# A change to a kernel

A Trainium2 kernel in raw Bass. Each change is traced through the code before it is run; then its result is given, and at the end why.

## The inputs

From the reference program:

~~~python
D_MODEL = 1024
BATCH = 1
SEQ = 512
DEPTH = 1
MIX_WIDTH = D_MODEL
ATTN_WIDTH = D_MODEL // 2
GDN_WIDTH = MIX_WIDTH - ATTN_WIDTH
DIFF_HEAD_DIM = 128
DIFF_QK_DIM = DIFF_HEAD_DIM // 2
DIFF_HEADS = ATTN_WIDTH // DIFF_HEAD_DIM
ATTN_BLOCK = 128
GDN_HEAD_DIM = 128
GDN_HEADS = GDN_WIDTH // GDN_HEAD_DIM
CONV_WIDTH = 4
GDN_CHUNK = 64
IN_COLS = 3 * ATTN_WIDTH + 4 * GDN_WIDTH + 2 * GDN_HEADS
N_KEYS = 128
N_EXPERTS = N_KEYS * N_KEYS
PEER_HEADS = 8
PEER_TOPK = 16
PEER_KEY_DIM = 256
PEER_HALF = PEER_KEY_DIM // 2
PEER_BLOCK = 128
MOD_CHUNKS = 6
NORM_EPS = 1e-6
NEG_INF = -1e30
kernel_name = "hymba_diffattn_gdn_peer_layer"
_drawn_inputs = setup_inputs
def setup_inputs(seed: int = 0) -> dict:
    key = jax.random.key(seed)
    ks = jax.random.split(key, 24)
    D = D_MODEL
    def nrm(k, shape, scale):
        return jax.random.normal(k, shape, jnp.float32) * scale
    dt = jnp.exp(jax.random.uniform(ks[10], (DEPTH, GDN_HEADS), jnp.float32,
                                    minval=math.log(1e-3), maxval=math.log(1e-1)))
    return {
        "x": nrm(ks[0], (BATCH, SEQ, D), 1.0),
        "c": nrm(ks[1], (BATCH, D), 1.0),
        "w_mod": nrm(ks[2], (DEPTH, D, MOD_CHUNKS * D), 0.5 * D ** -0.5),
        "b_mod": nrm(ks[3], (DEPTH, MOD_CHUNKS * D), 0.01),
        "pre_mix_gain": 1.0 + nrm(ks[4], (DEPTH, D), 0.02),
        "post_mix_gain": 1.0 + nrm(ks[5], (DEPTH, D), 0.02),
        "pre_ffn_gain": 1.0 + nrm(ks[6], (DEPTH, D), 0.02),
        "post_ffn_gain": 1.0 + nrm(ks[7], (DEPTH, D), 0.02),
        "w_in": nrm(ks[8], (DEPTH, D, IN_COLS), D ** -0.5),
        "conv_w": nrm(ks[9], (DEPTH, CONV_WIDTH, 3 * GDN_WIDTH), CONV_WIDTH ** -0.5),
        "a_log": jnp.log(jax.random.uniform(ks[11], (DEPTH, GDN_HEADS), jnp.float32,
                                             minval=1.0, maxval=16.0)),
        "dt_bias": dt + jnp.log(-jnp.expm1(-dt)),
        "lambda_q1": nrm(ks[12], (DEPTH, DIFF_QK_DIM), 0.1),
        "lambda_k1": nrm(ks[13], (DEPTH, DIFF_QK_DIM), 0.1),
        "lambda_q2": nrm(ks[14], (DEPTH, DIFF_QK_DIM), 0.1),
        "lambda_k2": nrm(ks[15], (DEPTH, DIFF_QK_DIM), 0.1),
        "attn_norm_gain": 1.0 + nrm(ks[16], (DEPTH, DIFF_HEAD_DIM), 0.02),
        "gdn_norm_gain": 1.0 + nrm(ks[17], (DEPTH, GDN_HEAD_DIM), 0.02),
        "w_out": nrm(ks[18], (DEPTH, MIX_WIDTH, D), MIX_WIDTH ** -0.5),
        "w_query": nrm(ks[19], (DEPTH, D, PEER_HEADS * PEER_KEY_DIM), D ** -0.5),
        "sub_keys": nrm(ks[20], (DEPTH, PEER_HEADS, 2, N_KEYS, PEER_HALF), PEER_HALF ** -0.5),
        "expert_down": nrm(ks[21], (DEPTH, N_EXPERTS, D), D ** -0.5),
        "expert_up": nrm(ks[22], (DEPTH, N_EXPERTS, D), D ** -0.5),
    }
def setup_inputs(seed=0):
    import zlib
    import numpy as np
    out = dict(_drawn_inputs(seed))
    spreads = {}
    factors = {'post_ffn_gain': 8.0, 'lambda_q2': 4.591, 'gdn_norm_gain': 3.018}
    for name, (base, spread) in spreads.items():
        noise = np.random.default_rng([zlib.crc32(name.encode()), seed]).standard_normal(out[name].shape)
        drawn = base * np.exp(spread * noise) if base else spread * noise
        out[name] = __import__('jax').numpy.asarray(drawn.astype(out[name].dtype))
    for name, factor in factors.items():
        out[name] = (out[name] * factor).astype(out[name].dtype)
    return out
~~~

## The kernel

This version passes the check below. Parts that the changes do not touch are left out, as marked.

~~~python
import math
from contextlib import ExitStack
import concourse.bass as bass
from concourse import mybir
F32 = mybir.dt.float32
F32R = mybir.dt.float32r
BF16 = mybir.dt.bfloat16
I32 = mybir.dt.int32
U32 = mybir.dt.uint32
ALU = mybir.AluOpType
ACT = mybir.ActivationFunctionType
AX_X = mybir.AxisListType.X
# ... lines 13 to 16 left out
NB = SEQ // P
H = 4
# ... lines 19 to 22 left out
CJ = 64
# ... lines 24 to 31 left out
T_VA, T_Z, T_KQ, T_GDN, T_OUT, T_QUERY = 0, 4, 8, 16, 28, 36
# ... lines 33 to 58 left out
GDN_ORDER = (4, 5, 6, 7, 0, 1, 2, 3, 8, 9, 10, 11)
# ... lines 60 to 64 left out
def build(nc, x, c, mod_tiles, mod_bias_col, gain_cols, in_tiles,
# ... lines 66 to 71 left out
    with ExitStack() as ctx:
        def sem(name):
            return ctx.enter_context(nc.semaphore(name))
# ... lines 75 to 88 left out
        small = at("small", [P, 64], F32)
# ... lines 90 to 121 left out
        Tm = at("Tm", [P, NB, 512], F32)
        TT = at("TT", [P, NB, 512], F32)
        PM = at("PM", [P, NB, 512], F32)
# ... lines 125 to 150 left out
        LT = at("LT", [P, NB, 512], F32, acts)
        LM = at("LM", [P, NB, 512], F32)
        QKT = at("QKT", [P, NB, 512], F32)
        wT = at("wT", [P, NB, 512], F32)
        egT = at("egT", [P, NB, 512], F32, cursor[0] - NB * 512 * 4)
        carried = vbeta[:, 0, :]
        E = vbeta
        v_copy = {10: state, 11: vnew}
        def out_weights(n):
            if n % 4 >= 2:
                return ((whi_x, wlo_x), (whi_y, wlo_y))[n % 4 - 2]
            return (whi[:, n % SPLIT, :].rearrange("p (a n) -> p a n", a=2),
                    wlo[:, n % SPLIT, :].rearrange("p (a n) -> p a n", a=2))
        def o_hi(k):
            return act_hi[:, k, :] if k < 4 else act_lo[:, k - 4, :]
# ... lines 166 to 171 stand in the diff
            return ap.rearrange("p (h n) -> p h n", h=H)
        conv_w = mrow[:, 0:48].rearrange("p (n j) -> p n j", n=12)
        hgain = mrow[:, 48:50]
        lam_in = mrow[:, 304:560]
        lam = mrow[:, 560:564]
        eps_t = small[:, 0:1]
        ssq = small[:, 4:8]
        rstd = small[:, 8:12]
# ... lines 180 to 189 stand in the diff
        CEXP_STEPS = (2, 3, 5, 6)
        SUMS_AT = 10
        ROW_BANK = (3, 4, 5, 2)
        GRAM_BANK = (6, 0, 3, 4)
        T1_BANK = (5, 2, 3, 4)
        def g16(i):
            return gsm[:, 16 * i:16 * i + 16]
        g_last = gsm[:, 144:160]
        sums = gsm[:, 216:264]
        cum, cum_last, k_sums, q_sums = (gsm[:, 216 + 16 * i:232 + 16 * i] for i in range(4))
        o_ms = gsm[:, 176:208]
# ... lines 201 to 204 left out
        bank = [ctx.enter_context(nc.psum_tensor(f"bank{i}", [P, 512], F32)) for i in range(8)]
# ... lines 206 to 253 left out
        tokcol = small[:, 60:64]
# ... lines 255 to 257 left out
        s_used = sem("split_used")
# ... lines 259 to 301 left out
        s_mx = sem("attn_max")
# ... lines 303 to 305 left out
        s_ptc = sem("attn_transposed_copied")
        s_av = sem("attn_values")
        s_oa = sem("attn_out_copied")
        s_gcol2 = sem("gdn_log_columns")
        s_row = sem("gdn_decay_rows")
        s_du = [sem("gdn_decay_args"), sem("gdn_decay_args_transposed")]
        s_de = sem("gdn_decay_exp")
        s_kg = sem("gdn_grams")
        s_tc = sem("inv_T_transpose_copied")
        s_tm = sem("inv_T_updated")
        s_tr = sem("inv_T_transposed")
        s_t0 = sem("inv_first_T")
# ... lines 318 to 323 stand in the diff
        s_td = sem("inv_T_ready")
        s_uw = sem("gdn_uw")
        s_uwc = sem("gdn_uw_copied")
        s_t1 = sem("inv_first_T_transposed")
        s_qg = sem("q_decayed")
        s_car = sem("scan_state_decayed")
        s_osq = sem("gdn_head_squares")
        s_asq = sem("attn_head_squares_then_roots")
        s_ams = sem("attn_mean_squares_then_inverse_roots")
        s_ona = sem("attn_heads_normed")
        s_wS = sem("scan_wS")
        s_vn = sem("scan_vnew")
# ... lines 336 to 393 left out
        def _(sp):
# ... lines 395 to 422 left out
            for n in range(T_KQ, T_OUT):
                for m in range(4 * n - 16, min(4 * n - 12, 40)):
                    load_mod(m)
                load_raw(n, in_tiles[n if n < T_GDN else T_GDN + GDN_ORDER[n - T_GDN]])
            for n in range(4):
                load_raw(T_OUT + n, out_tiles[n])
# ... lines 429 to 432 left out
            for n in range(4, 8):
                load_raw(T_OUT + n, out_tiles[n])
# ... lines 435 to 449 left out
            def down_tiles(t0, count):
                with sp.Fori(0, count // 4) as i:
                    for j in range(4):
                        t = i * 4 + (t0 + j)
# ... lines 454 to 493 left out
            for b in FINISH:
                for half in range(2):
                    if b == FINISH[-1] or half == 0:
                        sp.wait_ge(s_yo[b], half + 1)
                    if b == FINISH[-1]:
                        w = slice(half * 512, (half + 1) * 512)
                        dq(out[b][:, w], yo[:, b, w]).then_inc(s_out, 16)
                    elif half == 0:
                        dq(out[b], yo[:, b, :]).then_inc(s_out, 16)
            sp.wait_ge(s_out, 16 * (NB + 1))
        @block.gpsimd
        def _(pool):
            g = nc.gpsimd
# ... lines 507 to 512 stand in the diff
                   allow_small_or_imprecise_dtypes=True)
            g.iota(iota16[:], pattern=[[1, TOPK]], base=0, channel_multiplier=0,
                   allow_small_or_imprecise_dtypes=True)
            g.iota(iotaN[:], pattern=[[1, P]], base=0, channel_multiplier=0,
                   allow_small_or_imprecise_dtypes=True)
            g.iota(tokcol, pattern=[[P, NB]], base=0, channel_multiplier=1,
                   allow_small_or_imprecise_dtypes=True)
            g.drain()
            g.affine_select(out=ident[:], in_=ident[:], compare_op=ALU.not_equal, fill=1.0, base=0,
                            pattern=[[-1, P]], channel_multiplier=1).then_inc(s_pool, 1)
            def lo(n, j):
                pool.wait_ge(s_hi, n + 1)
                g.tensor_tensor(wlo[:, j % SPLIT, :], raw[:, j % RAW, :],
                                whi[:, j % SPLIT, :].bitcast(F32), ALU.subtract).then_inc(s_lo, 1)
            def lows(t0, t1):
                with pool.Fori(0, (t1 - t0) // RAW) as i:
                    for j in range(RAW):
                        lo(i * RAW + (t0 + j), t0 + j)
            def by_head(ap):
                return ap.rearrange("p (h n) -> p h n", h=H)
            pool.wait_ge(s_lo, T_KQ)
# ... lines 534 to 539 stand in the diff
                q = qkvT[:, 0:H, t * P:(t + 1) * P]
                last = g.tensor_tensor(q, q, by_head(egT[:, t, :]), ALU.mult)
            last.then_inc(s_qg, 1)
            for n in range(T_OUT, T_OUT + 2):
                lo(n, n)
            pool.wait_ge(s_uw, NB)
            for c in range(NCH - 1):
                pool.wait_ge(s_st, c + 1)
                g.tensor_tensor(by_head(carried), by_head(state[:]),
                                g_last[:, 4 * c:4 * c + 4].unsqueeze(2).to_broadcast([P, H, P]),
                                ALU.mult).then_inc(s_car, 1)
            for n in range(T_OUT + 2, T_QUERY):
                pool.wait_ge(s_hi, n + 1)
                h, l = out_weights(n)
                g.tensor_tensor(l[:], raw[:, n % RAW, :].rearrange("p (a n) -> p a n", a=2),
                                h[:].bitcast(F32), ALU.subtract).then_inc(s_lo, 1)
            lows(T_QUERY, T_DOWN)
            for n in range(T_DOWN, T_DOWN + POOL_DOWN):
                pool.wait_ge(s_hi, n + 1)
                g.tensor_tensor(wlo4[:, n % WSLOT, :], raw[:, n % RAW, :],
                                whi4[:, n % WSLOT, :].bitcast(F32), ALU.subtract).then_inc(s_lo, 1)
# ... lines 561 to 604 left out
        def _(act):
            sc = nc.scalar
            def hi(n):
                raw_wait(act, n)
                if n >= T_DOWN:
                    sc.copy(whi4[:, n % WSLOT, :], raw[:, n % RAW, :]).then_inc(s_hi, 1)
                    return
                if n >= SPLIT:
                    act.wait_ge(s_used, n - SPLIT + 1)
                sc.copy(whi[:, n % SPLIT, :], raw[:, n % RAW, :]).then_inc(s_hi, 1)
# ... lines 615 to 629 left out
            def x_copied(k):
                act.wait_ge(s_xT, k + 1)
                sc.copy(qkvT[:, k, :], bank[k][:]).then_inc(s_xcp, 1)
            def h_made(k):
# ... lines 634 to 643 left out
                sc.copy(act_hi[:, k, :], wk[:, k % 4, :]).then_inc(s_hhi, 1)
# ... lines 645 to 654 left out
            sc.copy(baw_hi[:], baw[:]).then_inc(s_bas, 1)
# ... lines 656 to 664 left out
            def shifted(half, buf):
                for k in range(KD + 1):
# ... lines 667 to 674 left out
                    if k >= 1:
# ... lines 676 to 679 left out
                        sc.copy(act_hi[:, k - 1, :], buf[:, (k - 1) % 4, :]).then_inc(s_hhi, 1)
            hi(T_KQ)
            act.wait_ge(s_used, T_KQ - 1)
            for b in range(NB):
                sc.copy(va[:, b, :], bank[b][:]).then_inc(s_nat, 1)
            hi(T_KQ + 1)
            act.wait_ge(s_used, T_KQ)
            for b in range(NB):
                sc.activation(zs[:, b, :], bank[4 + b][:], ACT.Silu).then_inc(s_nat, 1)
            def kq_copy(n):
                act.wait_ge(s_used, n + 1)
# ... lines 691 to 706 left out
            def exps(i):
                act.wait_ge(s_mx, i + 1)
                n = (i % NB + 1) * P
                for m in range(2):
                    last = sc.activation(pr[:, i % 2, m, 0:n], pr[:, i % 2, m, 0:n], ACT.Exp,
                                         bias=asm[:, i % 2, 2 + m:3 + m],
                                         accum_out=asm[:, i % 2, 4 + m:5 + m])
                last.then_inc(s_ex, 1)
            def copy_t(i):
# ... lines 716 to 719 left out
                sc.copy(pT[:, i % 2, 0:n], bank[6][:, 0:n]).then_inc(s_ptc, 1)
            for s in range(T_OUT - SLOT0):
# ... lines 722 to 725 left out
                if s == H * NB:
                    act.wait_ge(s_used, T_OUT - 1)
                    sc.copy(v_copy[10][:], bank[T_OUT % 2][:]).then_inc(s_vc, 1)
                    act.wait_ge(s_oa, SUMS_AT + 1)
                    sc.activation(k_sums, k_sums, ACT.Ln, bias=eps_t).then_inc(s_l2r, 1)
                    act.wait_ge(s_l2, 1)
                    sc.activation(q_sums, bank[2][:, 0:16], ACT.Ln, bias=eps_t).then_inc(s_l2r, 1)
                if s < H * NB:
                    exps(s)
                if 1 <= s <= H * NB:
                    copy_t(s - 1)
                if s in (10, 14):
                    g = (s - 10) // 4
                    c0 = GDN_ORDER[4 * g]
                    act.wait_ge(s_conv, 4 * g + 4)
                    sc.activation(qkvT[:, c0:c0 + 4, :], qkvT[:, c0:c0 + 4, :],
# ... lines 742 to 747 stand in the diff
            act.wait_ge(s_gcol2, 1)
            sc.activation(g16(G_BEXP), g16(G_B), ACT.Exp)
            sc.activation(g16(G_DEC), g16(G_DEC), ACT.Exp)
            sc.activation(g_last, cum_last, ACT.Exp)
            for t in range(NB):
                act.wait_ge(s_du[0], t + 1)
                sc.activation(E[:, t, :], E[:, t, :], ACT.Exp).then_inc(s_de, 1)
            act.wait_ge(s_used, T_OUT)
            sc.copy(v_copy[11][:], bank[(T_OUT - 1) % 2][:]).then_inc(s_vc, 1)
            def first_t(t):
                act.wait_ge(s_t1, t + 1)
                sc.copy(Tm[:, t, :], bank[T1_BANK[t]][:]).then_inc(s_td, 1)
# ... lines 760 to 767 left out
                last = sc.activation(qkvT[:, 8 + h, :], qkvT[:, 8 + h, :], ACT.Silu)
                if h == H - 1:
                    last.then_inc(s_silu, 1)
            def head_squares(b, g0, junk):
                for g in range(g0, g0 + H):
                    last = sc.activation(junk[:, b, (g % H) * HD:(g % H + 1) * HD],
                                         onat[:, b, g * HD:(g + 1) * HD], ACT.Square,
                                         accum_out=o_ms[:, 8 * b + g:8 * b + g + 1])
                return last
            for n in range(6 * NB):
                t = n % NB
                act.wait_ge(s_pp, n + 1)
# ... lines 780 to 786 stand in the diff
                    first_t(n + 2)
                if n in CEXP_STEPS:
                    c_exps(CEXP_STEPS.index(n))
                if n == VK_STEPS[0]:
                    hi(T_OUT + 1)
                if n in V_STEPS:
                    silu_v(V_STEPS.index(n))
                if n in ASQ_STEPS:
                    b = ASQ_STEPS.index(n)
                    act.wait_ge(s_oa, H * NB)
                    last = head_squares(b, 0, vbeta)
                    if b == NB - 1:
                        last.then_inc(s_asq, 1)
                if n == VK_STEPS[0] + 2:
                    act.wait_ge(s_ams, 1)
                    sc.activation(heads(0), heads(0), ACT.Sqrt).then_inc(s_asq, 1)
                if 2 <= n < 5 * NB + 2:
                    m = n - 2
                    act.wait_ge(s_tr, m + 1)
                    sc.copy(TT[:, m % NB, :], bank[4 + m % 2][:]).then_inc(s_tc, 1)
            for t in range(NB):
# ... lines 808 to 810 left out
                sc.copy(u[:, t, :], bank[2 * (t % 2)][:])
                sc.copy(wT[:, t, :], bank[2 * (t % 2) + 1][:]).then_inc(s_uwc, 1)
            def gate_copy(g):
                act.wait_ge(s_gsp, g + 1)
                for half in range(2):
                    last = sc.copy((gate_m, gate_f)[g][:, half * 512:(half + 1) * 512],
# ... lines 817 to 825 left out
            for c in range(NCH):
                act.wait_ge(s_qkv, c + 1)
                sc.copy(onat[:, c, 512:1024], bank[2 + c % 2][:]).then_inc(s_oc, 1)
# ... lines 829 to 831 left out
                head_squares(c, H, TT).then_inc(s_osq, 1)
# ... lines 833 to 837 left out
            def out_hi(n):
                raw_wait(act, n)
                if n >= T_OUT + 4:
                    act.wait_ge(s_used, n - 3)
                sc.copy(out_weights(n)[0][:], raw[:, n % RAW, :].rearrange("p (a n) -> p a n", a=2)
                        ).then_inc(s_hi, 1)
            out_hi(T_OUT + 2)
            out_hi(T_OUT + 3)
            for k in range(4, KD):
                o_rounded(k)
                if k % 2 == 0:
                    out_hi(T_OUT + 2 + k // 2)
# ... lines 850 to 853 left out
            out_hi(T_OUT + 6)
            out_hi(T_OUT + 7)
# ... lines 856 to 863 left out
            for b in range(NB):
                if b < NB - 1:
                    act.wait_ge(s_yb, b + 1)
                else:
                    act.wait_ge(s_used, T_QUERY)
# ... lines 869 to 882 left out
            def scores_copied(n):
                act.wait_ge(s_qs, n + 1)
                sc.copy(S[:, :, n, :], bank[4 + n % 2][:].rearrange("p (b n) -> p b n", b=NB)
                        ).then_inc(s_S, 1)
            for n in range(16):
                act.wait_ge(s_used, T_QUERY + n + 1)
                if n >= 2:
                    act.wait_ge(s_qs, n - 1)
                sc.copy(qTs[:, n % 2, :], bank[n % 4][:]).then_inc(s_qT, 1)
# ... lines 892 to 897 left out
            def hi_of_down(i, j, t0):
                n = T_DOWN + 3 + t0 + j
                act.wait_ge(s_raw[n % RAW], i * 16 + 16 * (n // RAW + 1))
                sc.copy(whi4[:, n % WSLOT, :], raw[:, n % RAW, :]).then_inc(s_hi, 1)
            def gelu_of(i, j, t0, guarded=True):
                act.wait_ge(s_used, i * 4 + (T_DOWN + t0 + j + 1))
                if guarded:
                    act.wait_ge(s_ast[j % 2], i * 32 + 16 * ((t0 + j) // 2))
                sc.activation(aout[:, j % 2, :], bank[DOWN_BANK[j]][:], ACT.Gelu).then_inc(s_act, 1)
            def down_tiles(t0, count):
                with act.Fori(0, count // 4) as i:
                    for j in range(4):
                        hi_of_down(i, j, t0)
                        gelu_of(i, j, t0)
# ... lines 912 to 929 left out
            def round_coef(t, j):
                act.wait_ge(s_cf, t + 1)
                sc.copy(chi[:, j % WSLOT, :], coef[:, j % WSLOT, :]).then_inc(s_chi, 1)
# ... lines 933 to 937 left out
            def up_ahead(t, i, j, more):
                if more:
                    act.wait_ge(s_used, t + T_UP)
# ... lines 941 to 943 left out
                    sc.copy(whi4[:, n % WSLOT, :], raw[:, n % RAW, :]).then_inc(s_hi, 1)
# ... lines 945 to 948 left out
            def out_square(b, half):
                w = slice(half * 512, (half + 1) * 512)
# ... lines 951 to 965 left out
        def _(pe):
            mm = nc.tensor.matmul
            def split_wait(n):
                pe.wait_ge(s_lo, n + 1)
            def column_tile(slot, out_bank, h_low=None, whi=whi, wlo=wlo, between=None):
                for k in range(KD):
# ... lines 972 to 975 left out
                    w = slice(k * P, (k + 1) * P)
                    mm(out_bank[:], whi[:, slot, w], act_hi[:, k, :], start=(k == 0), stop=False)
                    mm(out_bank[:], whi[:, slot, w], act_lo[:, k, :], start=False, stop=False)
                    last = mm(out_bank[:], wlo[:, slot, w], act_hi[:, k, :], start=False,
                              stop=(k == KD - 1))
                last.then_inc(s_used, 1)
            def natural_tile(slot, q, banks):
                for b in range(NB):
                    for kk in range(2):
                        k = 2 * q + kk
                        w = slice(kk * 512, (kk + 1) * 512)
                        a = slice(b * P, (b + 1) * P)
                        mm(banks[b][:], act_hi[:, k, a], whi[:, slot, w], start=(k == 0), stop=False)
                        mm(banks[b][:], act_hi[:, k, a], wlo[:, slot, w], start=False, stop=False)
                        last = mm(banks[b][:], act_lo[:, k, a], whi[:, slot, w], start=False,
                                  stop=(k == KD - 1))
                last.then_inc(s_used, 1)
            pe.wait_ge(s_pool, 1)
            pe.wait_ge(s_ssq, 1)
            for _ in range(WARM):
                mm(bank[0][:, 0:P], ident[:], ident[:], start=True, stop=True)
# ... lines 997 to 1011 left out
            for k in range(KD):
                mm(bank[2][0:8, :], baw_hi[:, k, :], act_hi[:, k, :], start=(k == 0), stop=False)
                mm(bank[2][0:8, :], baw_hi[:, k, :], act_lo[:, k, :], start=False, stop=False)
                last = mm(bank[2][0:8, :], baw_lo[:, k, :], act_hi[:, k, :], start=False,
# ... lines 1016 to 1025 left out
            def scores(i):
# ... lines 1027 to 1033 left out
                if i >= 2:
                    pe.wait_ge(s_mx, i - 1)
                for m in range(2):
                    r = slice(m * QK, (m + 1) * QK)
                    last = mm(bank[2 + 2 * (i % 2) + m][:, 0:(b + 1) * P], qaT[r, h, b * P:(b + 1) * P],
# ... lines 1039 to 1048 left out
            def values(i):
# ... lines 1050 to 1053 left out
                if i == SUMS_AT:
                    pe.wait_ge(s_sq, 4)
                    mm(bank[7][:, P:P + 16], masks[:, M_U, :], g16(G_LOG), start=True, stop=True)
                    mm(bank[7][:, P + 16:P + 32], ones[:], g16(G_LOG), start=True, stop=True)
                    norm_sums(4, bank[7], P + 32)
                for j in range(b + 1):
                    last = mm(bank[7][:, 0:HD], pT[:, i % 2, j * P:(j + 1) * P],
                              va[:, j, h * HD:(h + 1) * HD], start=(j == 0), stop=(j == b))
                last.then_inc(s_av, 1)
            def norm_sums(c0, to, w0):
                for t in range(NB):
                    for h in range(H):
                        w = w0 + 4 * t + h
                        last = mm(to[:, w:w + 1], l2r[:, c0 + h, t * P:(t + 1) * P], ones[:, 0:1],
                                  start=True, stop=True)
                return last
            def blk(t):
                return slice(t * P, (t + 1) * P)
            def hs(h):
                return slice(h * HD, (h + 1) * HD)
            def rows_of(column, t, to):
                for h in range(H):
                    last = mm(to[:, hs(h)], g16(column)[:, 4 * t + h:4 * t + h + 1].to_broadcast([P, P]),
                              ident[:], start=True, stop=True)
                last.then_inc(s_row, 1)
            def grams():
                for t in range(NB):
# ... lines 1081 to 1084 left out
                    for h in range(H):
                        last = mm(bank[GRAM_BANK[t]][:, hs(h)], qkvT[:, 4 + h, blk(t)], qkvT[:, 4 + h, blk(t)],
                                  start=True, stop=True)
                    last.then_inc(s_kg, 1)
            for s in range(T_OUT - SLOT0):
# ... lines 1090 to 1095 left out
                if n == T_OUT - 1:
                    pe.wait_ge(s_gcol2, 1)
                    pe.wait_ge(s_mx, H * NB)
# ... lines 1099 to 1108 left out
                if s == H * NB:
                    pe.wait_ge(s_sq, 8)
                    pe.wait_ge(s_mx, H * NB - 1)
# ... lines 1112 to 1116 left out
            def first_transposes(t):
                pe.wait_ge(s_t0, t + 1)
                for h in range(H):
                    last = nc.tensor.transpose(bank[T1_BANK[t]][:, hs(h)], TT[:, t, hs(h)], ident[:])
# ... lines 1121 to 1131 left out
            def qk_products(t):
# ... lines 1133 to 1136 left out
                for h in range(H):
                    last = mm(bank[7 - t % 2][:, hs(h)], qkvT[:, 4 + h, blk(t)], qkvT[:, h, blk(t)],
                              start=True, stop=True)
                last.then_inc(s_kg, 1)
            def vk_transposes(t):
                if t == 0:
                    pe.wait_ge(s_silu, 3)
                pe.wait_ge(s_vtd, NB + t)
                for h in range(H):
                    nc.tensor.transpose(bank[6][:, hs(h)], qkvT[:, 8 + h, blk(t)], ident[:])
                for h in range(H):
                    last = nc.tensor.transpose(bank[7][:, hs(h)], qkvT[:, 4 + h, blk(t)], ident[:])
# ... lines 1149 to 1165 stand in the diff
                pe.wait_ge(s_pc, n + 1)
                if n < NB:
                    pe.wait_ge(s_td, min(n + 2, NB))
                else:
                    pe.wait_ge(s_tc, n - NB + 1)
# ... lines 1171 to 1177 stand in the diff
                t = n % NB
                pe.wait_ge(s_tm, n + 1)
                if n == 0:
                    pe.wait_ge(s_td, NB)
                if n >= 2:
                    pe.wait_ge(s_tc, n - 1)
                for h in range(H):
                    last = nc.tensor.transpose(bank[4 + t % 2][:, hs(h)], Tm[:, t, hs(h)], ident[:])
                last.then_inc(s_tr, 1)
            def join_p(t):
                n = 5 * NB + t
                pe.wait_ge(s_tm, 4 * NB + t + 1)
                pe.wait_ge(s_pc, n - 1)
                for h in range(H):
                    last = mm(bank[t % 2][CJ:P, h * CJ:(h + 1) * CJ], LT[:, t, h * HD + CJ:(h + 1) * HD],
                              Tm[:, t, h * HD:h * HD + CJ], start=True, stop=True)
                last.then_inc(s_pp, 1)
            def join_t(t):
                pe.wait_ge(s_pc, 5 * NB + t + 1)
                pe.wait_ge(s_tc, 4 * NB + t + 1)
                if t < 2:
                    pe.wait_ge(s_tm, 5 * NB + t - 1)
                else:
                    pe.wait_ge(s_td, NB + t - 1)
                for h in range(H):
                    last = mm(bank[2 + t % 2][0:CJ, h * CJ:(h + 1) * CJ], PM[CJ:P, t, h * CJ:(h + 1) * CJ],
                              TT[CJ:P, t, h * HD + CJ:(h + 1) * HD], start=True, stop=True)
                last.then_inc(s_tt, 1)
            for n in range(6 * NB + 1):
# ... lines 1207 to 1222 left out
                if n in VK_STEPS:
                    vk_transposes(VK_STEPS.index(n))
            for t in range(NB):
# ... lines 1226 to 1231 left out
                for h in range(H):
                    mm(bank[2 * (t % 2)][:, hs(h)], TT[:, t, hs(h)], vbeta[:, t, hs(h)], start=True, stop=True)
                for h in range(H):
                    last = mm(bank[2 * (t % 2) + 1][:, hs(h)], kbeg[:, t, hs(h)], TT[:, t, hs(h)],
                              start=True, stop=True)
                last.then_inc(s_uw, 1)
            def gate_row(g):
                for k in range(KD):
                    last = mm(bank[GATE_BANK[g] + k // 4][:, blk(k % 4)],
# ... lines 1241 to 1258 left out
            for c in range(NCH):
                pe.wait_ge(s_st, c + 1)
                for h in range(H):
                    last = mm(bank[0][:, hs(h)], wT[:, c, hs(h)], state[:, hs(h)], start=True, stop=True)
# ... lines 1263 to 1267 left out
                for h in range(H):
                    mm(bank[2 + c % 2][:, hs(h)], qkvT[:, h, blk(c)], state[:, hs(h)], start=(h == 0),
                       stop=False, skip_group_check=True)
                pe.wait_ge(s_vn, c + 1)
                if c < NCH - 1:
                    for h in range(H):
                        last = mm(bank[1][:, hs(h)], kdec[:, c, hs(h)], vnew[:, hs(h)], start=True, stop=True)
                    last.then_inc(s_kv, 1)
                for h in range(H):
                    last = mm(bank[2 + c % 2][:, hs(h)], QKT[:, c, hs(h)], vnew[:, hs(h)],
# ... lines 1278 to 1282 left out
            def out_tile(n):
                split_wait(n)
                pe.wait_ge(s_olo, 2 * (n - T_OUT) + 2)
                h, l = out_weights(n)
                for b in range(NB):
                    if n == T_OUT and b == 2:
                        pe.wait_ge(s_oc, NCH)
                    for kk in range(2):
                        k = 2 * (n - T_OUT) + kk
                        mm(bank[b][:], o_hi(k)[:, blk(b)], h[:, kk, :], start=(k == 0), stop=False)
                        mm(bank[b][:], o_hi(k)[:, blk(b)], l[:, kk, :], start=False, stop=False)
                        last = mm(bank[b][:], o_lo(k)[:, blk(b)], h[:, kk, :], start=False, stop=(k == KD - 1))
                last.then_inc(s_used, 1)
            for n in range(T_OUT, T_OUT + 2):
                out_tile(n)
                for k in range(2 * (n - T_OUT) + 4, 2 * (n - T_OUT) + 6):
                    head_transposes(k)
            for n in range(T_OUT + 2, T_OUT + 4):
                out_tile(n)
            for b in range(NB):
                for q in range(4):
                    n = T_OUT + 4 + q
# ... lines 1305 to 1307 left out
                    for kk in range(2):
                        k = 2 * q + kk
                        o = bank[4 + b][:]
                        mm(o, o_hi(k)[:, blk(b)], h[:, kk, :], start=(k == 0), stop=False)
                        mm(o, o_hi(k)[:, blk(b)], l[:, kk, :], start=False, stop=False)
                        last = mm(o, o_lo(k)[:, blk(b)], h[:, kk, :], start=False, stop=(k == KD - 1))
                    if b == NB - 1:
                        last.then_inc(s_used, 1)
# ... lines 1316 to 1328 left out
            def key_scores(n):
# ... lines 1330 to 1334 left out
                for b in range(NB):
                    last = mm(bank[4 + n % 2][:, blk(b)], qTs[:, n % 2, blk(b)], keys[:, n, :],
# ... lines 1337 to 1365 left out
            def up_half(j, b, half, start, stop):
                a = blk(b)
                w = slice(half * 512, (half + 1) * 512)
                o = bank[2 * b + half][:]
                mm(o, chi[:, j % WSLOT, a], whi4[:, j % WSLOT, w], start=start, stop=False,
                   skip_group_check=True)
                mm(o, chi[:, j % WSLOT, a], wlo4[:, j % WSLOT, w], start=False, stop=False,
                   skip_group_check=True)
                return mm(o, clo[:, j % WSLOT, a], whi4[:, j % WSLOT, w], start=False, stop=stop,
                          skip_group_check=True)
            def up_tile(t, j, start):
# ... lines 1377 to 1383 left out
                last.then_inc(s_used, 1)
# ... lines 1385 to 1400 left out
        def _(dve):
            v = nc.vector
            tt, ts, stt = v.tensor_tensor, v.tensor_scalar, v.scalar_tensor_tensor
# ... lines 1404 to 1413 left out
            for k in range(6):
                ts(xk[:, k * P:(k + 1) * P], xo, k, None, ALU.logical_shift_right)
            v.drain()
            ts(masks[:, M_FIRST, :], xk[:, 0:P], 1, None, ALU.is_equal)
            ts(masks[:, MT:MT + 6, :], xk[:, 0:6 * P].rearrange("p (k n) -> p k n", k=6), 1, None,
               ALU.is_equal)
            v.drain()
            tt(masks[:, MT:MT + 6, :], masks[:, MT:MT + 6, :],
               lt.unsqueeze(1).to_broadcast([P, 6, P]), ALU.mult)
            tt(masks[:, M_FIRST, :], masks[:, M_FIRST, :], lt, ALU.mult)
            ts(masks[:, M_NOT_AFTER, :], lt, -1.0, -NEG, ALU.add, ALU.mult)
            ts(masks[:, M_NOT_U, :], masks[:, M_U, :], -1.0, -NEG, ALU.add, ALU.mult)
            ts(negm[:], rel[:], 0.0, NEG, ALU.is_lt, ALU.mult).then_inc(s_xij, 1)
# ... lines 1427 to 1434 left out
            def mod_columns(half, k0, k1):
                v.drain()
                w = slice(k0, k1)
# ... lines 1438 to 1447 left out
            def low(half, k, buf):
                dve.wait_ge(s_hhi, KD * half + k + 1)
                tt(act_lo[:, k, :], buf[:, k % 4, :], act_hi[:, k, :].bitcast(F32),
                   ALU.subtract).then_inc(s_hlo, 1)
            def weight_low(n):
                dve.wait_ge(s_hi, n + 1)
                tt(wlo[:, n % SPLIT, :], raw[:, n % RAW, :], whi[:, n % SPLIT, :].bitcast(F32),
                   ALU.subtract).then_inc(s_lo, 1)
# ... lines 1456 to 1461 left out
            for q in range(4):
                for m in range(4 * q, 4 * q + 4):
                    mod_tile(m)
                    if m == 0:
# ... lines 1466 to 1468 left out
                        for b in range(2, NB):
                            last = ts(xn[:, b, :], xn[:, b, :], rstd[:, b:b + 1], None, ALU.mult)
# ... lines 1471 to 1482 left out
            tt(baw_lo[:], baw[:], baw_hi[:].bitcast(F32), ALU.subtract).then_inc(s_bas, 1)
# ... lines 1484 to 1486 left out
            def conv_part(n, ps, j):
                c = GDN_ORDER[n]
                o = qkvT[:, c, :]
                if j == 3:
                    return ts(o, ps, conv_w[:, c, 3:4], None, ALU.mult)
# ... lines 1492 to 1495 left out
            def conv(n):
                dve.wait_ge(s_used, T_GDN + n + 1)
# ... lines 1498 to 1506 left out
            ts(hgain[:, 0:1], hgain[:, 0:1], 1.0 - LAMBDA_INIT, None, ALU.mult)
# ... lines 1508 to 1512 left out
            tt(lam[:, 2:3], lam[:, 0:1], lam[:, 1:2], ALU.subtract)
            v.drain()
            ts(lam[:, 2:3], lam[:, 2:3], LAMBDA_INIT, -1.0, ALU.add, ALU.mult)
# ... lines 1516 to 1525 left out
            ts(g16(G_BETA), g16(G_BETA), 1.0, None, ALU.add)
            ts(g16(G_LNB), g16(G_LNB), -1.0, LOG_FLOOR, ALU.mult, ALU.max)
# ... lines 1528 to 1532 left out
            def biased(i):
                h, b = divmod(i, NB)
                n = (b + 1) * P
                if b == 0:
                    stt(out=bias[:, h % 2, :], in0=rel[:], scalar=-(2.0 ** (-8.0 * (h + 1) / H)),
                        in1=negm[:], op0=ALU.mult, op1=ALU.add)
                    v.drain()
                dve.wait_ge(s_sc, i + 1)
                if i >= 2:
                    dve.wait_ge(s_pt, i - 1)
                for m in range(2):
                    v.tensor_tensor_reduce(out=pr[:, i % 2, m, 0:n], in0=bank[2 + 2 * (i % 2) + m][:, 0:n],
# ... lines 1545 to 1551 stand in the diff
                a = asm[:, i % 2, 4:6]
                v.reciprocal(a, a)
                v.drain()
                tt(a[:, 1:2], a[:, 1:2], lam[:, 2:3], ALU.mult)
                ts(pr[:, i % 2, 0, 0:n], pr[:, i % 2, 0, 0:n], a[:, 0:1], None, ALU.mult)
                v.drain()
                stt(out=pr[:, i % 2, 0, 0:n], in0=pr[:, i % 2, 1, 0:n], scalar=a[:, 1:2],
                    in1=pr[:, i % 2, 0, 0:n], op0=ALU.mult, op1=ALU.add).then_inc(s_pd, 1)
            def attn_out(i):
                h, b = divmod(i, NB)
                dve.wait_ge(s_av, i + 1)
# ... lines 1563 to 1566 left out
            def k_columns():
# ... lines 1568 to 1572 left out
                tt(g16(G_DEC), cum_last, g16(G_A), ALU.subtract).then_inc(s_gcol2, 1)
            def q_column():
# ... lines 1575 to 1577 left out
                ts(g16(G_C), g16(G_C), math.log(HD ** -0.5), None, ALU.add).then_inc(s_gcol2, 1)
            def decay_args(out, t, row_bank, mask):
                for h in range(H):
                    w = slice(h * HD, (h + 1) * HD)
                    last = stt(out=out[:, t, w], in0=bank[row_bank][:, w],
                               scalar=g16(G_A)[:, 4 * t + h:4 * t + h + 1], in1=masks[:, mask, :],
                               op0=ALU.subtract, op1=ALU.add)
                return last
            v.drain()
            for s in range(T_OUT - SLOT0):
# ... lines 1588 to 1595 left out
                if EARLY + 2 * s == 38:
                    mod_columns(1, 0, KD)
                if T_GDN <= SLOT0 + s < T_OUT - 2:
                    conv(SLOT0 + s - T_GDN)
                if s < H * NB:
                    difference(s)
            for t in range(NB):
                dve.wait_ge(s_row, t + 1)
                decay_args(E, t, ROW_BANK[t], M_NOT_AFTER).then_inc(s_du[0], 1)
            attn_out(H * NB - 1)
            q_column()
# ... lines 1607 to 1613 stand in the diff
                tt(by_head(TT[:, t, :]), ident[:].unsqueeze(1).to_broadcast([P, H, P]),
                   by_head(TT[:, t, :]), ALU.subtract).then_inc(s_t0, 1)
            def c_args(t):
                dve.wait_ge(s_row, NB + t + 1)
                decay_args(QKT, t, 7 - t % 2, M_NOT_U).then_inc(s_du[1], 1)
            def decayed_qk(t):
                dve.wait_ge(s_ce, t + 1)
                dve.wait_ge(s_kg, NB + t + 1)
# ... lines 1622 to 1629 stand in the diff
                for t in pair:
                    level_factors(t)
                v.drain()
                for t in pair:
                    first_level(t)
# ... lines 1635 to 1644 stand in the diff
                tt(by_head(vbeta[:, t, :]), by_head(bank[6][:]), bc(g16(G_BETA), t), ALU.mult)
                tt(by_head(kbeg[:, t, :]), by_head(bank[7][:]), bc(g16(G_BEXP), t), ALU.mult)
                tt(by_head(kdec[:, t, :]), by_head(bank[7][:]), bc(g16(G_DEC), t),
                   ALU.mult).then_inc(s_vtd, 1)
# ... lines 1649 to 1655 stand in the diff
                   bank[2 + t % 2][0:CJ, 0:H * CJ].rearrange("p (h n) -> p h n", h=H), -1.0, None,
                   ALU.mult).then_inc(s_td, 1)
            for n in range(5 * NB):
                updated(n)
                if n + 1 in CROW_STEPS:
                    c_args(CROW_STEPS.index(n + 1) + 1)
                for m, steps in CONV_STEPS.items():
                    if n in steps:
                        if n == steps[0]:
                            dve.wait_ge(s_vc, m - 9)
                        last = conv_part(m, v_copy[m][:], 3 - steps.index(n))
# ... lines 1667 to 1673 left out
                if n in VK_STEPS:
                    if n == VK_STEPS[0]:
                        dve.wait_ge(s_asq, 1)
                        ts(heads(0), heads(0), 1.0 / HD, EPS, ALU.mult, ALU.add).then_inc(s_ams, 1)
                    scaled_vk(VK_STEPS.index(n))
                if n == VK_STEPS[3]:
                    dve.wait_ge(s_asq, 2)
                    v.reciprocal(heads(0), heads(0))
                if n + NB < 5 * NB:
                    v.drain()
                    masked(n + NB)
            for t in range(NB):
                joined(t)
            for b in range(NB):
                o = by_head(onat[:, b, 0:512])
                tt(o, o, o_ms[:, 8 * b:8 * b + 4].unsqueeze(2).to_broadcast([P, H, P]),
                   ALU.mult).then_inc(s_ona, 1)
            def mean_squares(t):
                dve.wait_ge(s_osq, t + 1)
                rows = o_ms[:, 8 * t + 4:8 * t + 8]
                ts(rows, rows, 1.0 / HD, EPS, ALU.mult, ALU.add).then_inc(s_oms, 1)
# ... lines 1695 to 1698 left out
            def normed_heads(t):
# ... lines 1700 to 1704 left out
                tt(by_head(o), by_head(o), rows.unsqueeze(2).to_broadcast([P, H, P]),
                   ALU.mult).then_inc(s_on, 1)
            def o_remainder(k):
                dve.wait_ge(s_ohi, k + 1)
                stt(out=o_lo(k), in0=bank[6 + k % 2][:], scalar=hgain[:, k // 4:k // 4 + 1],
                    in1=o_hi(k).bitcast(F32), op0=ALU.mult, op1=ALU.subtract).then_inc(s_olo, 1)
            dve.wait_ge(s_uwc, NB)
            for c in range(NCH):
                dve.wait_ge(s_wS, c + 1)
                tt(vnew[:], u[:, c, :], bank[0][:], ALU.subtract).then_inc(s_vn, 1)
# ... lines 1715 to 1734 left out
            def block_mean(b):
# ... lines 1736 to 1738 left out
                ts(rstd[:, b:b + 1], rstd[:, b:b + 1], 1.0 / D, EPS, ALU.mult, ALU.add).then_inc(s_ym, 1)
# ... lines 1740 to 1743 left out
            def y_by_gate(b, half):
                w = slice(half * 512, (half + 1) * 512)
                tt(xs2[:, b, w], bank[4 * half + b][:], gate_m[:, w], ALU.mult)
            def x1_mean(b):
                dve.wait_ge(s_ssq, 3 + b)
                ts(rx[:, b:b + 1], ssq[:, b:b + 1], 1.0 / D, EPS, ALU.mult, ALU.add).then_inc(s_msq, 1)
# ... lines 1750 to 1769 left out
            ts(xs2[:, NB - 1, :], xn[:, NB - 1, :], rx[:, NB - 1:NB], None, ALU.mult).then_inc(s_xs1, 1)
            for k in range(0, KD, 2):
# ... lines 1772 to 1774 left out
                ts(hfl2[:, (k + 1) % 4, :], bank[4 + (k + 1) % 4][:], acol[:, 1, k + 1:k + 2], bcol[:, 1, k + 1:k + 2],
# ... lines 1776 to 1779 left out
            def splits(count):
                for _ in range(count):
# ... lines 1782 to 1785 left out
                    tt(wlo4[:, n % WSLOT, :], raw[:, n % RAW, :], whi4[:, n % WSLOT, :].bitcast(F32),
                       ALU.subtract).then_inc(s_lo, 1)
                    split[0] += 1
            def top16(lists, between):
# ... lines 1790 to 1800 left out
                first, second = slice(0, 8), slice(8, 16)
# ... lines 1802 to 1821 left out
            def sparse_picks():
                ts(idx_row[:], esp[:], float(N_TILES * P), None, ALU.add)
                ts(idx_act[:], esp[:], float(SEQ), tokcol[:, NG:NB], ALU.mult, ALU.add)
                v.tensor_copy(gsp[:], pick[:, 2, :]).then_inc(s_idx, 1)
            def merge(b):
# ... lines 1827 to 1830 left out
                ts(cell[:], esp[:], float(TD), tokcol[:, b:b + 1], ALU.mult, ALU.add)
                ts(spare[:], iotaN[:], float(P), tokcol[:, b:b + 1], ALU.mult, ALU.add)
                v.drain()
                v.tensor_copy(first_f[:], first_u[:])
                stt(out=spare[:], in0=spare[:], scalar=float(CELLS + b * P * (PICKS - 1)), in1=cell[:],
                    op0=ALU.add, op1=ALU.subtract)
# ... lines 1837 to 1882 left out
            def retrieve(b):
# ... lines 1884 to 1893 left out
                tt(best[:], best[:], gsum[:, 0:PH].unsqueeze(2).to_broadcast([P, PH, TOPK]),
                   ALU.subtract).then_inc(s_best, 1)
                flat = match[:].rearrange("p h k a -> p (h k) a")
                for m, (op, arg) in enumerate([(ALU.logical_shift_right, 4), (ALU.bitwise_and, 15)]):
                    ts(posi[:], pos[:], arg, None, op)
# ... lines 1899 to 1941 left out
            def clo_of(t):
                dve.wait_ge(s_chi, t + 1)
                tt(clo[:, t % WSLOT, :], coef[:, t % WSLOT, :], chi[:, t % WSLOT, :].bitcast(F32),
                   ALU.subtract).then_inc(s_clo, 1)
            def add_row(k):
                q = k // APICK
                if k % APICK == 0:
                    w = slice(k, k + APICK)
# ... lines 1950 to 1954 left out
                if k == 0:
                    ts(ysp[:], rows[:, 0, :], c, None, ALU.mult).then_inc(s_axpy, 1)
# ... lines 1957 to 1979 left out
            def finish(n):
                b = FINISH[n]
                def by_gate(half):
                    w = slice(half * 512, (half + 1) * 512)
# ... lines 1984 to 1989 left out
                ts(rstd[:, b:b + 1], rstd[:, b:b + 1], 1.0 / D, EPS, ALU.mult, ALU.add).then_inc(s_ym, 1)
# ... lines 1991 to 1994 left out
                for half in range(2):
                    w = slice(half * 512, (half + 1) * 512)
# ... lines 1997 to 2055 left out
~~~

## The check

Each version is built for the chip and then run in the instruction-level simulator with its race detector on. The run must end, and the outputs must be finite and agree with the reference within bounds. A version can fail by a data race, a semaphore race, a deadlock, NaN or inf, wrong values, a read of memory that it has not written, or a refusal by the build. The simulator fills memory that was never written with NaN and refuses most reads of bytes that still belong to an earlier tile.

## Change 1, to the kernel above

~~~diff
--- before.py
+++ after.py
@@ -166,6 +166,12 @@
         def o_lo(k):
             return act_hi[:, k + 4, :] if k < 4 else act_lo[:, k, :]
         M_NOT_AFTER, M_NOT_U, M_U, M_FIRST, MT = 0, 1, 2, 3, 4
+        def half_of(h):
+            return slice(h * CJ, (h + 1) * CJ)
+        def first_runs(ap, n):
+            return ap.rearrange("p (g z c) -> p g z c", z=2, c=2 << n // NB)[:, :, 0, :]
+        def by_run(ap, n):
+            return ap.rearrange("p (g c) -> p g c", c=2 << n // NB)
         def mask4(m):
             return masks[:, m, :].unsqueeze(1).to_broadcast([P, H, P])
         def by_head(ap):
@@ -180,10 +186,11 @@
         ssq2 = small[:, 32:40]
         asm = small[:, 40:52].rearrange("p (s v) -> p s v", s=2)
         rx = small[:, 56:60]
+        none2 = small[:, 52:54]
         G_BETA, G_Y, G_AY, G_SP, G_LNB, G_A, G_DEC, G_BEXP, G_LOG = range(9)
         G_C, G_B = G_Y, G_AY
         QK_STEPS = (6, 7, 8, 9)
-        VK_STEPS = (10, 12, 14, 16)
+        VK_STEPS = (11, 13, 15, 17)
         V_STEPS = (6, 7, 8, 9)
         CONV_STEPS = {10: (2, 3, 4, 5), 11: (5, 6, 7, 8)}
         CROW_STEPS = (1, 4, 5)
@@ -318,6 +325,8 @@
         s_vt = sem("gdn_vk_transposed")
         s_vtd = sem("gdn_qk_and_vk_scaled")
         s_lm = sem("inv_masked")
+        s_lm0 = sem("inv_first_level_masked")
+        s_lt = sem("inv_L_ready")
         s_pp = sem("inv_P")
         s_pc = sem("inv_P_copied")
         s_tt = sem("inv_update")
@@ -507,6 +516,7 @@
             g.memset(ident[:], 0.0)
             g.memset(ones[:], 1.0)
             g.memset(small[:, 0:1], EPS)
+            g.memset(none2, 0.0)
             g.iota(xij[:, 0, :], pattern=[[0, P]], base=0, channel_multiplier=1)
             g.iota(xij[:, 1, :], pattern=[[1, P]], base=0, channel_multiplier=0)
             g.iota(rel[:], pattern=[[-1, 512]], base=384, channel_multiplier=1,
@@ -534,6 +544,11 @@
             lows(T_KQ, T_OUT)
             pool.wait_ge(s_sc, H * NB)
             g.memset(zeros[:], 0.0).then_inc(s_zm, 1)
+            pool.wait_ge(s_used, T_OUT)
+            for t in range(NB):
+                pool.wait_ge(s_lt, t + 1)
+                g.tensor_tensor(by_head(LM[:, t, :]), by_head(LT[:, t, :]), mask4(MT + 1), ALU.mult
+                                ).then_inc(s_lm0, 1)
             pool.wait_ge(s_kg, 2 * NB)
             pool.wait_ge(s_ce, NB)
             for t in range(NB):
@@ -742,6 +757,9 @@
                                   ACT.Silu).then_inc(s_silu, 1)
                     if g == 0:
                         act.wait_ge(s_modu, 40)
+                if s in (11, 14):
+                    g = (s - 11) // 3
+                    c0 = GDN_ORDER[4 * g]
                     act.wait_ge(s_silu, g + 1)
                     for n in range(c0, c0 + 4):
                         sc.activation(l2r[:, n, :], qkvT[:, n, :], ACT.Square).then_inc(s_sq, 1)
@@ -780,7 +798,7 @@
                 if n >= NB:
                     act.wait_ge(s_tt, n - NB + 1)
                 if n < 5 * NB:
-                    sc.copy(PM[:, t, :], bank[t % 2][:]).then_inc(s_pc, 1)
+                    sc.copy(PM[:, t, 0:H * CJ], bank[t % 2][:, 0:H * CJ]).then_inc(s_pc, 1)
                 else:
                     sc.copy(PM[CJ:P, t, 0:H * CJ], bank[t % 2][CJ:P, 0:H * CJ]).then_inc(s_pc, 1)
                 if n < 2:
@@ -1149,17 +1167,19 @@
                 last.then_inc(s_vt, 1)
             def level_p(n):
                 t = n % NB
-                pe.wait_ge(s_lm, n + 1)
                 if n < NB:
+                    pe.wait_ge(s_lm0, n + 1)
                     pe.wait_ge(s_td, n + 1)
                     if n == 1:
                         pe.wait_ge(s_vc, 2)
                 else:
+                    pe.wait_ge(s_lm, n - NB + 1)
                     pe.wait_ge(s_tm, n - NB + 1)
                 if n >= 2:
                     pe.wait_ge(s_pc, n - 1)
                 for h in range(H):
-                    last = mm(bank[t % 2][:, hs(h)], LM[:, t, hs(h)], Tm[:, t, hs(h)], start=True, stop=True)
+                    last = mm(by_run(bank[t % 2][:, half_of(h)], n), LM[:, t, hs(h)],
+                              first_runs(Tm[:, t, hs(h)], n), start=True, stop=True)
                 last.then_inc(s_pp, 1)
             def level_t(n):
                 k, t = divmod(n, NB)
@@ -1171,7 +1191,7 @@
                 if n >= 2:
                     pe.wait_ge(s_tm, n - 1)
                 for h in range(H):
-                    last = mm(bank[2 + t % 2][:, hs(h)], TT[:, t, hs(h)], PM[:, t, hs(h)],
+                    last = mm(bank[2 + t % 2][:, half_of(h)], TT[:, t, hs(h)], PM[:, t, half_of(h)],
                               start=True, stop=True)
                 last.then_inc(s_tt, 1)
             def t_transposes(n):
@@ -1545,7 +1565,7 @@
                                            in1=bias[:, h % 2, 512 - n:512], scale=1.0, scalar=-3e38,
                                            op0=ALU.add, op1=ALU.max, accum_out=asm[:, i % 2, m:m + 1])
                 v.drain()
-                ts(asm[:, i % 2, 2:4], asm[:, i % 2, 0:2], -1.0, None, ALU.mult).then_inc(s_mx, 1)
+                tt(asm[:, i % 2, 2:4], none2, asm[:, i % 2, 0:2], ALU.subtract).then_inc(s_mx, 1)
             def difference(i):
                 n = (i % NB + 1) * P
                 dve.wait_ge(s_ex, i + 1)
@@ -1607,7 +1627,7 @@
             def level_factors(t):
                 dve.wait_ge(s_kg, t + 1)
                 dve.wait_ge(s_de, t + 1)
-                tt(LT[:, t, :], E[:, t, :], bank[GRAM_BANK[t]][:], ALU.mult)
+                tt(LT[:, t, :], E[:, t, :], bank[GRAM_BANK[t]][:], ALU.mult).then_inc(s_lt, 1)
             def first_level(t):
                 tt(by_head(TT[:, t, :]), by_head(LT[:, t, :]), mask4(M_FIRST), ALU.mult)
             def first_inverse(t):
@@ -1622,8 +1642,7 @@
                 tt(QKT[:, t, :], QKT[:, t, :], bank[7 - t % 2][:], ALU.mult).then_inc(s_vtd, 1)
             def masked(n):
                 k, t = divmod(n, NB)
-                if k >= 1:
-                    dve.wait_ge(s_pp, n - NB + 1)
+                dve.wait_ge(s_pp, n - NB + 1)
                 tt(by_head(LM[:, t, :]), by_head(LT[:, t, :]), mask4(MT + 1 + k), ALU.mult).then_inc(s_lm, 1)
             for t0 in (0, 2):
                 pair = (t0, t0 + 1)
@@ -1635,10 +1654,6 @@
                 v.drain()
                 for t in pair:
                     first_inverse(t)
-                if t0 == 0:
-                    dve.wait_ge(s_used, T_OUT)
-                for t in pair:
-                    masked(t)
             c_args(0)
             def scaled_vk(t):
                 dve.wait_ge(s_vt, t + 1)
@@ -1649,7 +1664,8 @@
             def updated(n):
                 k, t = divmod(n, NB)
                 dve.wait_ge(s_tt, n + 1)
-                tt(Tm[:, t, :], Tm[:, t, :], bank[2 + t % 2][:], ALU.subtract).then_inc(s_tm, 1)
+                new = first_runs(Tm[:, t, :], n)
+                tt(new, new, by_run(bank[2 + t % 2][:, 0:H * CJ], n), ALU.subtract).then_inc(s_tm, 1)
             def joined(t):
                 dve.wait_ge(s_tt, 5 * NB + t + 1)
                 ts(by_head(TT[0:CJ, t, :])[:, :, CJ:HD],
~~~

### Trace

1. The hunks, in order.
 - Helpers `half_of`, `first_runs`, `by_run` are added: views of Tm, PM and banks.
 - `none2 = small[:, 52:54]` is added, and VK_STEPS becomes (11, 13, 15, 17).
 - Semaphores `s_lm0` and `s_lt` are added.
 - Pool zeroes `none2`.
 - Pool makes the level-0 LM from LT and the masks, after s_used and s_lt.
 - ACT: the key squares move from s=10 to s=11; the second group stays at 14.
 - ACT copies PM columns 0:256 only.
 - PE: `level_p` takes new waits and compacted columns, and `level_t` is compacted.
 - DVE: the negation becomes `none2 - asm`, `level_factors` increments s_lt, and `masked` always waits on s_pp.
 - DVE: the level-0 `masked` calls and the wait on s_used T_OUT are removed, and `updated` writes first runs only.

2. Compaction algebra. `2 << n // NB` parses as 2 << (n // NB): n=0 gives c=2, n=9 gives c=8, n=19 gives c=32. The mask `MT + 1 + k` selects index pairs with `xo >> (k+1) == 1`, so they differ in the bit of value 2<<k = c. In `level_p`, lhsT=LM gives the masked L times Tm. `join_p` takes rows CJ.. of L against the first CJ columns of Tm, so L is lower. Off-diagonal L has rows in the second run and columns in the first run of each 2c group, and Tm is block diagonal in c. The product is therefore nonzero only in first-run columns, and so is T times it. The dropped columns were exact zeros. The highest mask index is MT+5, inside the six built.

3. Shapes. Per head, Tm[:, t, hs(h)] becomes [P, 64/c, c], with c=2 giving 32 groups and c=32 giving 2. The output half_of(h) is 64 columns, viewed as [P, 64/c, c]. In `updated`, the 512-wide view has 256/c groups and so does bank 0:256; head h owns groups 64h/c onward on both sides. Order agrees. Destination and source partitions come from dim 0, and PSUM is written contiguously inside one bank. A start=True on the next head clears bits but not data, and each product is a single matmul, so nothing is lost. `level_t` reads PM half_of(h), up to 256, which is what ACT copies. The join copies and reads 0:256 on the upper partitions. No unwritten PM column is read.

4. Is LM level 0 ordered? Pool waits s_used T_OUT, then s_lt t+1, and reads LT. `level_p(0)` waits s_lm0 1, and t=3 waits 4. The next writer, `masked(4)`, waits s_pp 1, the product that read LM[0]. Level 1 waits `s_lm >= n - NB + 1`: n=4 gives 1 and n=19 gives 16, with exactly 16 increments from `masked(n + NB)`, n=0..15. The printed lines show no other waiter on s_lm; lines 1207 to 1222 are left out. LT is not rewritten in the inverse. The masks were written by DVE long before its s_lt increment, with drains between.

5. The LM wait formerly also protected banks. GRAM_BANK[1] is 0, and `level_p(0)` writes bank 0. Could it overtake `level_factors(1)`'s read, now that Pool starts after s_lt 1? `level_p(0)` also waits s_td 1, which needs s_t1 1, then s_t0 1, from `first_inverse(0)`. That comes after both `level_factors` of the pair and two drains, so bank 0 has been read. `level_p(1)` waits s_vc 2 for bank 1. `level_t(0)` in bank 2 waits s_td 2, the copy out of T1_BANK[1]; `level_t(1)` in bank 3 waits s_td 3, and `t_transposes(0)` in bank 4 waits s_td 4. All closed through s_td.

6. DVE no longer waits s_used T_OUT. What did that guard besides LM? LT, LM, QKT and wT start at `acts`, presumably over act_hi and act_lo, so `c_args(0)` writing QKT could meet the last column tile's reads. It waits `s_row >= NB + 1`, a row for column C. The fifth row needs `q_column`, which comes on DVE after all four decay arguments and `attn_out(15)`. Matmuls complete in program order, so s_row NB+1 covers a last tile issued earlier. The exact place of that row is in left-out lines. CROW_STEPS puts the other three inside the inverse loop, which suggests the first is near its start, after the tile. This is the least visible point. `updated(0)` and later sit behind s_tt, which follows s_lm0 and so s_used T_OUT.

7. Can Pool deadlock? It has already done lows through T_OUT and waited s_sc 16. s_used T_OUT comes from PE's last tile, and s_lt from DVE, which needs s_kg and s_de. PE waits s_lm0 only after those. Pool's following waits (s_kg 8, s_ce 4) come later in PE and ACT order. No cycle.

8. Squares at s=11. `values(10)` waits s_sq 4. It also reads pT of item 10, written by `copy_t(10)`, which ACT runs at s=11 just before the squares. The squares then need only s_silu 1, ACT's own earlier increment. At s=14, g is 1 in both blocks and c0=GDN_ORDER[4]=0; s_sq reaches 8 before PE needs it at s=16. No hang, and the order of increments is kept.

9. VK_STEPS. PE transposes at 11 wait s_silu 3 and s_vtd 4, the latter from QK steps 6 to 9. DVE step 11 waits s_asq 1 before overwriting vbeta, so the junk squares stay ordered; ASQ_STEPS is not printed, but the wait occurs one step later, with `masked(14)` issued rather than `masked(13)`, so ACT can advance further. ACT at 13 waits s_ams 1 from DVE step 11. That step needs s_tt 12, thus s_pc 12 and s_tc 8, both given by ACT before 13. DVE step 17 waits s_asq 2 from ACT step 13. The loop runs to 19, so all four are reached. After the reciprocal at 17, s_tm 20 leads through join_p and s_tt back to DVE before the onat product: ordered.

10. `none2`. Columns 52:54 lie between asm (40:52) and rx (56:60); printed names do not overlap, though lines 206 to 253 are left out. Pool writes it before `g.drain()`, then s_pool. DVE's masks derive from Pool's xij, also before that increment. 0 - x equals -x for the Exp bias. Both SBUF inputs start at partition 0, so no quadrant trap exists.

11. Operand rules for Pool's new multiply: all operands are in SBUF, with no PSUM. Its partition split stays per core, and LT comes from DVE behind a semaphore. No new tensor is allocated, and two more semaphores are added to a total that cannot be formed from the printed lines.

12. Weighing: no certain fault was found. Residual risks are QKT's first write in step 6 (closed by `dve.wait_ge(s_row, NB + t + 1)` if the row follows the tile), a hidden user of small 52:54, and an unseen s_lm wait. The riskiest new access, `level_p(0)` into bank 0, is closed by `pe.wait_ge(s_td, n + 1)`. The version is forecast to pass.

Verdict before the run: it passes the check (chance of passing: 83 in 100).

### Result

The version passed the check. It also gave the right result on a Trainium2 chip.

## Why change 1 passed

A near version failed with a semaphore race:

~~~text
SemaphoreRace: DVE (I-8037) increments semaphore 178:inv_masked from 4 to 5 and is not ordered after PE (I-5395)'s wait for it >= 3, which can be met by Pool (I-794) (incremented it to 3) and also by this update: on hardware the wait may pass after either.
~~~

From that version to this one:

~~~diff
--- before.py
+++ after.py
@@ -326,4 +326,5 @@
         s_vtd = sem("gdn_qk_and_vk_scaled")
         s_lm = sem("inv_masked")
+        s_lm0 = sem("inv_first_level_masked")
         s_lt = sem("inv_L_ready")
         s_pp = sem("inv_P")
@@ -548,5 +549,5 @@
                 pool.wait_ge(s_lt, t + 1)
                 g.tensor_tensor(by_head(LM[:, t, :]), by_head(LT[:, t, :]), mask4(MT + 1), ALU.mult
-                                ).then_inc(s_lm, 1)
+                                ).then_inc(s_lm0, 1)
             pool.wait_ge(s_kg, 2 * NB)
             pool.wait_ge(s_ce, NB)
@@ -1167,10 +1168,11 @@
             def level_p(n):
                 t = n % NB
-                pe.wait_ge(s_lm, n + 1)
                 if n < NB:
+                    pe.wait_ge(s_lm0, n + 1)
                     pe.wait_ge(s_td, n + 1)
                     if n == 1:
                         pe.wait_ge(s_vc, 2)
                 else:
+                    pe.wait_ge(s_lm, n - NB + 1)
                     pe.wait_ge(s_tm, n - NB + 1)
                 if n >= 2:
~~~

The easiest place to break was the count behind the masks. `LM` now has two producers: Pool makes level 0 and DVE makes the later levels in `masked`. In the near version both incremented `s_lm`, and PE waited `pe.wait_ge(s_lm, n + 1)` at every level.

The message shows the result. PE's wait for >= 3 is `level_p(2)`, meant for Pool's third product. DVE's increment from 4 to 5 fits `masked(4)`, which likely is the update named. That call waits only for `s_pp` 1 and comes after `updated(0)`, which waits for `s_tt` 1; nothing printed puts it after PE's wait for 3 or after Pool's third increment. Had Pool stood at 2, DVE's increment could have met the wait with `LM[:, 2, :]` unwritten (not run).

The passing version gives each producer its own count: Pool's `.then_inc(s_lm0, 1)` with `pe.wait_ge(s_lm0, n + 1)`, and DVE's `s_lm` with `pe.wait_ge(s_lm, n - NB + 1)`. Four and 16 increments meet waits 1 to 4 and 1 to 16. Before change 1, DVE alone incremented `s_lm`, in queue order.

The deciding rule comes from the message: an increment that can meet a wait must be ordered after it, or after the increments that the wait counted, if another engine's increment can meet it too.

The trace in hindsight. The forecast was right. Step 4 decided it by recounting both waits ("n=4 gives 1 and n=19 gives 16"), yet it never said that one shared count would race between Pool and DVE, and step 12 called bank 0 the riskiest access instead.

In step 5, `level_p(1)` in bank 1 is kept by `pe.wait_ge(s_vc, 2)` as well as through s_td.

Step 6 rested on left-out lines for the fifth row and on a guess ("presumably") for the address at `acts`; step 10 rested on unprinted names for columns 52:54. The simulator pass shows no race or wrong value there; the right result on the chip is a separate run.

To carry over. When a change moves the first few increments of a semaphore to another engine, check whether the remaining engine's first increment is ordered, for every wait meant for the moved ones, after that wait or after the increments that it counts; if not, add a wait that orders it so, or give the two producers separate semaphores and recounted waits.
